# A change to a kernel

A Trainium2 kernel in raw Bass. Each change is traced through the code before it is run; then its result is given, and at the end why.

## The inputs

From the reference program:

~~~python
D_MODEL = 1024
BATCH = 1
SEQ = 1024
DEPTH = 2
DEC_BATCH = 8
DEC_SEQ = 8
PAST_LEN = 8192
PAGE_SIZE = 128
HEAD_DIM = 64
A_WIDTH = D_MODEL // 4
B_WIDTH = D_MODEL // 2
C_WIDTH = D_MODEL - A_WIDTH - B_WIDTH
A_HEADS = A_WIDTH // HEAD_DIM
B_HEADS = B_WIDTH // HEAD_DIM
B_KV_HEADS = B_HEADS // 2
C_HEADS = C_WIDTH // HEAD_DIM
MIX_WIDTH = A_WIDTH + B_WIDTH + C_WIDTH
IDX_HEADS = 8
IDX_DIM = 64
TOPK_MAX = 256
Q_BLOCK = 128
ROT_DIM = HEAD_DIM // 4
ROPE_THETA = 500000.0
MLSTM_CHUNK = 64
DECAY_LORA = 64
AAA_LORA = 64
GATE_LORA = 128
RWKV_LN_EPS = 64e-5
NORM_EPS = 1e-6
D_FF = ((8 * D_MODEL + 767) // 768) * 256
A_SPLITS = (A_WIDTH, A_WIDTH, A_WIDTH, A_WIDTH, 2 * A_HEADS)
B_SPLITS = (B_WIDTH, B_KV_HEADS * HEAD_DIM, B_KV_HEADS * HEAD_DIM,
            IDX_HEADS * IDX_DIM, IDX_DIM, IDX_HEADS)
C_SPLITS = (C_WIDTH, C_WIDTH, C_WIDTH, DECAY_LORA, AAA_LORA, GATE_LORA)
A_PROJ = sum(A_SPLITS)
B_PROJ = sum(B_SPLITS)
C_PROJ = sum(C_SPLITS)
~~~

The reference program's inputs, by name, type and shape:

~~~text
x_prompt: float32 [1, 1024, 1024]
x_sample: float32 [8, 8, 1024]
cache_k: float32 [2, 640, 128, 4, 64]
cache_v: float32 [2, 640, 128, 4, 64]
cache_idx_k: float32 [2, 640, 128, 64]
state_mlstm_C: float32 [2, 8, 4, 64, 64]
state_mlstm_n: float32 [2, 8, 4, 64]
state_mlstm_m: float32 [2, 8, 4]
state_rwkv_shift: float32 [2, 8, 1024]
state_rwkv_S: float32 [2, 8, 4, 64, 64]
page_table: int32 [8, 64]
norm_mix: float32 [2, 1024]
w_in: float32 [2, 1024, 3664]
mlstm_gate_b: float32 [2, 8]
mlstm_norm: float32 [2, 256]
rwkv_mu: float32 [2, 1024]
rwkv_w0: float32 [2, 256]
rwkv_w2: float32 [2, 64, 256]
rwkv_a0: float32 [2, 256]
rwkv_a2: float32 [2, 64, 256]
rwkv_g2: float32 [2, 128, 256]
rwkv_k_k: float32 [2, 256]
rwkv_k_a: float32 [2, 256]
rwkv_r_k: float32 [2, 4, 64]
rwkv_ln_w: float32 [2, 256]
rwkv_ln_b: float32 [2, 256]
w_out: float32 [2, 1024, 1024]
norm_ffn: float32 [2, 1024]
w_gate: float32 [2, 1024, 2816]
w_up: float32 [2, 1024, 2816]
w_down: float32 [2, 2816, 1024]
norm_final: float32 [1024]
~~~

## The kernel

This version passes the check below. Parts that the changes do not touch are left out, as marked.

~~~python
from contextlib import ExitStack
import math
import numpy as np
import concourse.bass as bass
from concourse import mybir
F32 = mybir.dt.float32
U32 = mybir.dt.uint32
I32 = mybir.dt.int32
ALU = mybir.AluOpType
ACT = mybir.ActivationFunctionType
AX = mybir.AxisListType.X
P = 128
D = 1024
KT = D // P
SEQ = 1024
DEPTH = 2
DB = 8
DT = 8
NS = DB * DT
# ... lines 20 to 22 left out
HD = 64
AH = 4
AW = 256
BW = 512
BH = 8
KVH = 4
CH = 4
# ... lines 30 to 34 left out
PAST = NPAGES * PAGE
HALF = PAST // 2
# ... lines 37 to 51 left out
NEG = -1e30
CHUNK = 64
class Stage:
# ... lines 55 to 60 left out
    def sb(self, name, shape, dt=F32):
        return self.ctx.enter_context(self.nc.sbuf_tensor(name, shape, dt, allow_name_mangling=True))
    def ps(self, name, shape):
        return self.ctx.enter_context(self.nc.psum_tensor(name, shape, F32, allow_name_mangling=True))
    def sem(self, name):
        s = self.nc.alloc_semaphore(name=f"{name}_{self.nc.next_id()}")
        self.sems.append(s)
        return s
# ... lines 69 to 79 left out
        self.eng, self.sem, self.n = eng, sem, 0
# ... lines 81 to 93 left out
def stage_project(nc, l, io, sc, const):
    with Stage(nc) as st:
# ... lines 96 to 103 left out
        rt = st.sb("rt", [P, 3, 12, 16])
# ... lines 105 to 107 left out
        pt = [st.ps(f"pt{i}", [P, 4, P]) for i in range(3)]
# ... lines 109 to 111 left out
            def _(sp):
                for k in range(KT):
                    sp.dma_start(w[:, k, :], layer(io["w_in"], l)[k * P:(k + 1) * P, :]).then_inc(w_loaded, 16)
                sp.dma_start(g[:, :], all_rows(layer(io["norm_mix"], l)[0, :])).then_inc(w_loaded, 16)
                sp.wait_ge(w_loaded, 16 * (KT + 1))
        st.close_sems()
        with nc.Fori(0, TILES) as i:
# ... lines 119 to 126 left out
            chain_s = st.sem("dve_chain")
# ... lines 128 to 130 left out
            stored = st.sem("stored")
            with nc.Block() as block:
# ... lines 133 to 155 left out
                def _(act):
                    act.wait_ge(x_loaded, 32)
                    act.activation(sq[:, :], x[:, :], ACT.Square, accum_out=stat[:, 0:1]).then_inc(sumsq, 1)
                    act.wait_ge(sumsq, 1)
                    act.activation(stat[:, 1:2], stat[:, 0:1], ACT.Sqrt, bias=const["eps"][:, 0:1], scale=1.0 / D).then_inc(root, 1)
                    for n, (c0, cw) in enumerate(PROJ_CHUNKS):
                        act.wait_ge(chunk_done, n + 1)
                        act.activation(pr[:, c0:c0 + cw], pp[n % 4][:, 0:cw], ACT.Copy).then_inc(chunk_out, 1)
# ... lines 164 to 197 left out
                def _(pe):
                    ident = const["ident"][:, :]
# ... lines 200 to 223 left out
        with nc.Block() as block:
            @block.sync
            def _(sp):
# ... lines 227 to 229 left out
                S = SEQ
# ... lines 231 to 240 left out
def stage_mlstm(nc, l, io, sc, const):
    H1 = HD + 1
    def group(seqs, W, tiles, row0, tag):
        G, L = seqs, W // seqs
        with Stage(nc) as st:
# ... lines 246 to 258 left out
            dg = st.sb("dec_diag", [AH, AH, G])
            decb = st.sb("dec_b", [HD, AH, G])
            r = st.sb("rows", [AH, 4, W])
# ... lines 262 to 265 left out
            S = st.sb("scores", [P, AH, W])
# ... lines 267 to 285 left out
            pS = st.ps("p_scores", [P, 512])
# ... lines 287 to 290 left out
            ident = const["ident"]
            loaded = st.sem("loaded")
# ... lines 293 to 335 left out
            def body(i):
                S_ = st.sem
# ... lines 338 to 340 left out
                E_r, s_p, s_r, v_r, in_p, it_p = S_("decay_ready"), S_("s_psum"), S_("s_ready"), S_("v_ready"), S_("intra"), S_("inter")
                kw_r, st_p, chain_s, ms_r, rt_r, og_e, y_r, stored = S_("kw_ready"), S_("state_psum"), S_("dve_chain"), S_("ms"), S_("root"), S_("og_exp"), S_("y_ready"), S_("stored")
# ... lines 343 to 345 left out
                    def _(sp):
                        rr = i * P + row0
                        sp.dma_start(a[:, :], rows_at(sc["pa"], rr)).then_inc(a_loaded, 16)
                        sp.wait_ge(y_r, 1)
                        sp.dma_start(sc["y"][bass.ds(rr, W), 0:AW], og[0:W, 1, :]).then_inc(stored, 16)
                        sp.wait_ge(stored, 16)
# ... lines 352 to 449 left out
                            dve.tensor_tensor_scan(b[:, s], const["ones"][0:AH, 0:L], fr[:, 3, s], 0.0, ALU.mult, ALU.add)
# ... lines 451 to 515 left out
            stored = st.sem("stored")
# ... lines 517 to 529 left out
                def _(dve):
                    for bb in range(G):
                        dve.wait_ge(turned, bb + 1)
                        dve.tensor_copy(nat[:, bb, :, :].rearrange("p h k -> p (h k)"), pC[bb % 2][0:HD, 0:2 * P]).then_inc(copied, 1)
                    dve.wait_ge(turned, G + 1)
                    dve.tensor_copy(nn[:, :].rearrange("p (a k) -> p a k", k=HD), pq[0:G, 0:4, 0:HD]).then_inc(copied, 1)
# ... lines 536 to 546 left out
def stage_rwkv(nc, l, io, sc, const):
    def group(seqs, W, tiles, row0, tag):
# ... lines 549 to 554 left out
        with Stage(nc) as st:
# ... lines 556 to 583 left out
            X = st.sb("X", [P, CH, W])
# ... lines 585 to 587 left out
            U = st.sb("U", [P, CH, HD])
# ... lines 589 to 597 left out
            ident = const["ident"]
            masks = const["masks"]
# ... lines 600 to 605 left out
            loaded = st.sem("loaded")
            zeroed = st.sem("zeroed")
# ... lines 608 to 645 left out
            def body(i):
                S_ = st.sem
# ... lines 648 to 652 left out
                var_r, std_r, y_r, stored, chain_s, msk_r = (S_(n) for n in ("var", "std", "y_ready", "stored", "dve_chain", "masked"))
                with nc.Block() as block:
                    @block.sync
                    def _(sp):
                        rr = i * P + row0
                        sp.dma_start(x[:, :], rows_at(sc["pc"], rr)).then_inc(x_loaded, 16)
                        sp.dma_start(pv[:, :], rows_at(sc["prev"], rr)).then_inc(x_loaded, 16)
                        sp.wait_ge(y_r, 1)
                        sp.dma_start(sc["y"][bass.ds(rr, W), AW + BW:D], yq[0:W, :, :].rearrange("p h d -> p (h d)")).then_inc(stored, 16)
                        sp.wait_ge(stored, 16)
# ... lines 663 to 897 left out
            stored = st.sem("stored")
            with nc.Block() as block:
                @block.tensor
                def _(pe):
                    for bb in range(NG):
                        if bb >= 2:
                            pe.wait_ge(copied, bb - 1)
                        for k in range(CH):
                            ins = pe.transpose(bk[bb % 2][0:HD, k * HD:(k + 1) * HD], ST[:, k, bb, :], ident[0:HD, 0:HD])
                        ins.then_inc(turned, 1)
                @block.vector
                def _(dve):
                    for bb in range(NG):
                        dve.wait_ge(turned, bb + 1)
                        dve.tensor_copy(nat[:, bb, :, :], hv(bk[bb % 2], HD)).then_inc(copied, 1)
                @block.sync
                def _(sp):
                    sp.wait_ge(copied, NG)
                    for bb in range(NG):
                        sp.dma_start(layer(io[tag + "_rwkv_S"], l)[bb].rearrange("h v k -> v h k"), nat[:, bb]).then_inc(stored, 16)
                    sp.wait_ge(stored, 16 * NG)
    group(1, P, NT, 0, "p")
    group(DB, NS, 1, SEQ, "s")
def stage_prompt_dsa(nc, l, io, sc, const):
    STRUCK = -3e38
    with Stage(nc) as st:
# ... lines 924 to 926 left out
        qT = st.sb("qT", [P, 4, P])
# ... lines 928 to 931 left out
        bias = st.sb("sel_bias", [P, SEQ])
# ... lines 933 to 936 left out
        mx = st.sb("mx", [P, 4, BH])
        o = st.sb("o", [P, BH, HD])
        ps = [st.ps(f"ps{b}", [P, 2, 512]) for b in range(2)]
        pt = st.ps("pt", [P, 2, 4, P])
        po = [st.ps(f"po{b}", [P, 512]) for b in range(2)]
        ident = const["ident"]
        loaded = st.sem("loaded")
        with nc.Block() as block:
            @block.sync
            def _(sp):
                sp.dma_start(kT[:, :, :], sc["kT"][:, :, 0:SEQ].rearrange("a p n -> p a n")).then_inc(loaded, 16)
                sp.dma_start(ikT[:, :], sc["ikT"][:, 0:SEQ]).then_inc(loaded, 16)
                sp.dma_start(v[:, :, :], sc["v"][0:SEQ, :].rearrange("(t p) n -> p t n", p=P)).then_inc(loaded, 16)
                sp.wait_ge(loaded, 48)
        st.close_sems()
        def tile(i):
# ... lines 953 to 955 left out
            q_loaded, idx_p, idx_r, idx_used, sel_r = (st.sem(n) for n in ("q_loaded", "idx_psum", "idx_relu", "idx_added", "selected"))
            s_p, s_r, mx_r, p_r, pt_p, pt_a, pt_d, o_p, o_r, stored, chain_s = (st.sem(n) for n in (
# ... lines 958 to 1042 left out
                        chain(dve.tensor_tensor(acc[:, N - P:N], acc[:, N - P:N], const["masks"][:, CAUSAL_QK, :], ALU.add))
# ... lines 1044 to 1049 left out
                        chain(dve.tensor_copy(bias[:, N - P:N], const["masks"][:, CAUSAL_QK, :]))
# ... lines 1051 to 1074 left out
OFFS = 16
RUNS = PAGE // OFFS
SUB = 4
GT_ = HALF // P
STRUCK_OUT = -3e38
def stage_sample_index(nc, l, io, sc, const):
    table = io["cache_idx_k"].rearrange("l n (c o) d -> (l n c) (o d)", o=OFFS)
    with Stage(nc) as st:
        ik = [st.sb(f"ik{n}", [P, OFFS * HD]) for n in range(4)]
        idx = st.sb("idx", [P, 4], U32)
# ... lines 1085 to 1088 left out
        kt = [st.sb(f"ikT{b}", [P, 4, P]) for b in range(2)]
        rl = [st.sb(f"relu{b}", [P, 512]) for b in range(2)]
        rown = st.sb("row_new", [DT, NS])
        rows = st.sb("row", [DT, 2, HALF])
        pt = [st.ps(f"pt{b}", [P, 4, P]) for b in range(2)]
        pi = [st.ps(f"pi{b}", [P, 512]) for b in range(2)]
        pw = [st.ps(f"pw{b}", [DT, 2, 512]) for b in range(2)]
        ident = const["ident"]
        zeroed = st.sem("zeroed")
        chain_s = st.sem("dve_chain")
        loaded = st.sem("loaded")
# ... lines 1100 to 1102 left out
            def _(sp):
                sp.dma_start(pages[:, :], io["pages"]).then_inc(loaded, 16)
                sp.dma_start(ikn[:, :], sc["ikT"][0:HD, SEQ:SEQ + NS]).then_inc(loaded, 16)
                sp.wait_ge(loaded, 32)
# ... lines 1107 to 1115 left out
                    dve.tensor_scalar(const["runs"][:, :, j], pf[:, :], const["sub"][:, j:j + 1], None, ALU.add)
                chain(dve.tensor_scalar(const["lbase"][:, :], const["lbase"][:, :], float(io["cache_k"].shape[1] * RUNS), None, ALU.add))
        st.close_sems()
        with nc.Fori(0, DB) as b:
# ... lines 1120 to 1122 left out
            got = [got0, got1, got2, got3]
            with nc.Block() as block:
                @block.gpsimd
                def _(pool):
                    pool.wait_ge(idx_r, 1)
                    for n in range(4):
                        pool.indirect_dma_start(ik[n][:, :], None, table, bass.IndirectOffsetOnAxis(ap=idx[:, n:n + 1], axis=0)).then_inc(got[n], 16)
                @block.sync
                def _(sp):
                    c = bass.ds(b * DT + SEQ, DT)
                    with nc.allow_non_contiguous_dma(reason="a few words"):
                        for o2 in range(2):
                            for e in range(2):
                                for j in range(4):
                                    sp.dma_start(iq[HD * o2:HD * o2 + HD, o2, 2 * j + e, :], sc["iqT"][j, HD * e:HD * e + HD, c]).then_inc(q_loaded, 16)
                            for h in range(IH):
                                r = HD * o2 + DT * h
                                sp.dma_start(iwc[r:r + DT, 0:1], sc["iw"][c, h:h + 1]).then_inc(q_loaded, 16)
                    sp.wait_ge(w_r, 16)
                    sp.wait_ge(nw_r, 1)
                    for f in range(2):
                        sp.dma_start(sc["score"][bass.ds(b * DT + f * NS, DT), :], rows[:, f, :]).then_inc(stored, 16)
                    sp.dma_start(sc["score_new"][bass.ds(b * DT, DT), :], rown[:, :]).then_inc(stored, 16)
                    sp.wait_ge(stored, 48)
                @block.tensor
                def _(pe):
                    pe.wait_ge(q_loaded, 16 * 32)
                    pe.matmul(pi[0][0:HD, 0:NS], iq[0:HD, 0, :, :].rearrange("p h t -> p (h t)"), ikn[:, :], start=True, stop=True).then_inc(n_p, 1)
# ... lines 1151 to 1154 left out
                    def turn(m):
                        if m % 2 == 0:
                            pe.wait_ge(got[m // 2], 16)
# ... lines 1158 to 1162 left out
                        ins.then_inc(kt_p, 1)
                    def score(m):
# ... lines 1165 to 1167 left out
                        pe.matmul(pi[m % 2][:, :], iq[:, :, :, :].rearrange("p a h t -> p (a h t)"), kt[m % 2][:, :, :], start=True, stop=True).then_inc(i_p, 1)
# ... lines 1169 to 1185 left out
                def _(act):
                    act.wait_ge(n_p, 1)
# ... lines 1188 to 1196 left out
                def _(dve):
                    chain = Chain(dve, chain_s)
                    dve.tensor_copy(idx[:, :], const["runs"][:, bass.ds(b * 2, 2), :].rearrange("p f j -> p (f j)")).then_inc(idx_r, 1)
                    dve.wait_ge(q_loaded, 16 * 32)
                    chain(dve.tensor_scalar(iwc[:, 1:2], iwc[:, 0:1], IH ** -0.5, None, ALU.mult))
                    dve.tensor_scalar(pk[:, :, :].rearrange("p a t -> p (a t)"), const["masks"][:, PICK, 0:2 * DT], iwc[:, 1:2], None, ALU.mult).then_inc(pk_r, 1)
                    dve.wait_ge(nw_p, 1)
                    dve.tensor_copy(rown[:, :], pw[0][:, 0, 0:NS]).then_inc(nw_r, 1)
                    def copy_kt(m):
                        dve.wait_ge(kt_p, m + 1)
                        if m >= 2:
                            dve.wait_ge(i_p, m - 1)
                        dve.tensor_copy(kt[m % 2][:, :, :], pt[m % 2][:, :, :]).then_inc(kt_r, 1)
                    def place(m):
                        f, j, hi = m // 4, m // 2 % 2, m % 2
                        dve.wait_ge(w_p, m + 1)
                        for o2 in range(2):
                            dst = rows[:, f, :].rearrange("p (g j c o k q) -> p j o k q g c", g=32, j=2, c=SUB, o=2, k=4)[:, j, hi, :, o2, :, :]
# ... lines 1215 to 1224 left out
def stage_sample_select(nc, l, io, sc, const):
    with Stage(nc) as st:
        s = st.sb("s", [P, HALF])
        wk = st.sb("work", [P, HALF])
        eq = st.sb("eq", [P, HALF])
        ones = st.sb("ones_row", [P, HALF])
# ... lines 1231 to 1237 left out
        bn = st.sb("bias_new", [NS, NS])
        loaded, cand_r, moved, merged, spread, sel_r, stored, chain_s, new_r = (st.sem(n) for n in (
            "loaded", "cand_ready", "moved", "merged", "spread", "sel_ready", "stored", "dve_chain", "new_ready"))
        with nc.Block() as block:
            @block.sync
            def _(sp):
# ... lines 1244 to 1253 left out
                sp.dma_start(sc["bias_new"], bn[:, :]).then_inc(stored, 16)
                sp.wait_ge(sel_r, 2)
                for j in range(2):
                    sp.dma_start(sc["bias"][:, j * HALF // 2:(j + 1) * HALF // 2], wk[:, j * HALF // 2:(j + 1) * HALF // 2]).then_inc(stored, 16)
                sp.wait_ge(stored, 48)
            @block.vector
            def _(dve):
                chain = Chain(dve, chain_s)
                dve.memset(ones[:, :], 1.0)
# ... lines 1263 to 1271 left out
                chain(dve.tensor_tensor(cm[:, 2 * TOPK:], cm[:, 2 * TOPK:], const["masks"][0:NS, CAUSAL_QK8, 0:NS], ALU.add))
# ... lines 1273 to 1276 left out
                dve.tensor_scalar(bn[:, :], cw[:, 2 * TOPK:], STRUCK_OUT / 2, NEG, ALU.is_gt, ALU.mult).then_inc(new_r, 1)
                for f in range(2):
                    c = slice(f * TOPK, (f + 1) * TOPK)
                    dve.tensor_copy(cnt[:, 2 * f:2 * f + 1], top[:, 7:8])
                    chain(dve.tensor_scalar(tmp[:, :], cw[:, c], STRUCK_OUT / 2, 0.0, ALU.is_lt, ALU.add, accum_out=cnt[:, 4:5]))
                    chain(dve.tensor_scalar(tmp[:, :], cm[:, c], top[:, 7:8], 0.0, ALU.is_gt, ALU.add, accum_out=cnt[:, 5:6]))
                    chain(dve.tensor_tensor(cnt[:, 2 * f + 1:2 * f + 2], cnt[:, 4:5], cnt[:, 5:6], ALU.subtract))
                dve.tensor_copy(tmp[:, 0:1], cnt[:, 0:1]).then_inc(merged, 1)
                dve.wait_ge(spread, 32)
                chain(dve.tensor_scalar(eq[:, :], s[:, :], thr[:, 0:1], None, ALU.is_equal))
                chain(dve.tensor_tensor_scan(wk[:, :], ones[:, :], eq[:, :], 0.0, ALU.mult, ALU.add))
                chain(dve.scalar_tensor_tensor(out=eq[:, :], in0=wk[:, :], scalar=thr[:, 1:2], in1=eq[:, :], op0=ALU.is_le, op1=ALU.mult))
                chain(dve.scalar_tensor_tensor(out=eq[:, :], in0=s[:, :], scalar=thr[:, 0:1], in1=eq[:, :], op0=ALU.is_gt, op1=ALU.add))
                for j in range(2):
                    src = eq[:, :].rearrange("p (g j c o) -> p j o g c", g=32, j=2, c=SUB)[:, j]
                    dst = wk[:, j * HALF // 2:(j + 1) * HALF // 2].rearrange("p (o g c) -> p o g c", o=OFFS, g=32)
                    dve.tensor_scalar(dst, src, -1.0, -NEG, ALU.add, ALU.mult).then_inc(sel_r, 1)
def stage_sample_attend(nc, l, io, sc, const):
    tk = io["cache_k"].rearrange("l n (c o) h d -> (l n c) (o h d)", o=OFFS)
    tv = io["cache_v"].rearrange("l n (c o) h d -> (l n c) (o h d)", o=OFFS)
# ... lines 1297 to 1466 stand in the diff
        w = st.sb("w_out", [P, KT, D])
        g = st.sb("g_ffn", [P, D])
        x = st.sb("x_tile", [P, D])
        y = st.sb("y_tile", [P, D])
        xn = st.sb("xn", [P, D])
        sq = st.sb("sq", [P, D])
        yT = st.sb("yT", [P, KT, P])
        nT = st.sb("nT", [P, KT, P])
        stat = st.sb("stat", [P, 4])
        pm = [st.ps(f"pm{i}", [P, 512]) for i in range(2)]
        pt = [st.ps(f"pt{i}", [P, 4, P]) for i in range(4)]
        w_loaded = st.sem("w_loaded")
        with nc.Block() as block:
            @block.sync
            def _(sp):
                for k in range(KT):
                    sp.dma_start(w[:, k, :], layer(io["w_out"], l)[k * P:(k + 1) * P, :]).then_inc(w_loaded, 16)
                sp.dma_start(g[:, :], all_rows(layer(io["norm_ffn"], l)[0, :])).then_inc(w_loaded, 16)
                sp.wait_ge(w_loaded, 16 * (KT + 1))
        st.close_sems()
        with nc.Fori(0, TILES) as i:
# ... lines 1488 to 1495 left out
            chain_s = st.sem("dve_chain")
# ... lines 1497 to 1499 left out
            stored = st.sem("stored")
            with nc.Block() as block:
                @block.sync
                def _(sp):
# ... lines 1504 to 1509 left out
                    sp.dma_start(sc["nT"][:, :, bass.ds(r, P)], nT[:, :, :]).then_inc(stored, 16)
                    sp.wait_ge(stored, 32)
                @block.tensor
                def _(pe):
                    ident = const["ident"][:, :]
                    pe.wait_ge(y_loaded, 16)
                    for k in range(KT):
                        ins = pe.transpose(pt[k // 4][:, k % 4, :], y[:, k * P:(k + 1) * P], ident)
# ... lines 1518 to 1520 left out
                    for n in range(2):
                        for k in range(KT):
                            ins = pe.matmul(pm[n][:, :], yT[:, k, :], w[:, k, n * 512:(n + 1) * 512],
# ... lines 1524 to 1526 left out
                    for k in range(KT):
                        ins = pe.transpose(pt[2 + k // 4][:, k % 4, :], xn[:, k * P:(k + 1) * P], ident)
# ... lines 1529 to 1531 left out
                def _(act):
                    act.wait_ge(yT_psum, 2)
                    act.activation(yT[:, 4:8, :], pt[1][:, :, :], ACT.Copy).then_inc(yT_ready, 1)
# ... lines 1535 to 1537 left out
                    act.activation(stat[:, 1:2], stat[:, 0:1], ACT.Sqrt, bias=const["eps"][:, 0:1], scale=1.0 / D).then_inc(root, 1)
                    act.wait_ge(nT_psum, 2)
                    act.activation(nT[:, 4:8, :], pt[3][:, :, :], ACT.Copy).then_inc(nT_ready, 1)
                @block.vector
                def _(dve):
                    chain = Chain(dve, chain_s)
                    dve.wait_ge(yT_psum, 1)
                    dve.tensor_copy(yT[:, 0:4, :], pt[0][:, :, :]).then_inc(yT_ready, 1)
                    dve.wait_ge(x_loaded, 16)
                    for n in range(2):
                        dve.wait_ge(mixed, n + 1)
                        c = slice(n * 512, (n + 1) * 512)
                        dve.tensor_tensor(x[:, c], pm[n][:, :], x[:, c], ALU.add).then_inc(x_new, 1)
                    dve.wait_ge(root, 1)
                    chain(dve.reciprocal(stat[:, 2:3], stat[:, 1:2]))
# ... lines 1553 to 1556 left out
                    dve.tensor_copy(nT[:, 0:4, :], pt[2][:, :, :]).then_inc(nT_ready, 1)
            st.close_sems()
FF_COLS = ((0, 512), (512, 512), (1024, 128))
def stage_ffn_up(nc, l, io, sc, const):
    with Stage(nc) as st:
# ... lines 1562 to 1567 left out
        pg = [st.ps(f"pg{i}", [P, 512]) for i in range(3)]
        pu = [st.ps(f"pu{i}", [P, 512]) for i in range(3)]
        def weights(which, f):
            return layer(io[which], l)[:, bass.ds(f * P, P)].rearrange("(k p) n -> p k n", p=P)
        loaded = st.sem("loaded")
        with nc.Block() as block:
            @block.sync
            def _(sp):
                sp.dma_start(nT[:, :, :], sc["nT"]).then_inc(loaded, 16)
                for k, which in enumerate(("w_gate", "w_up")):
                    sp.dma_start(wb[0][:, k, :, :], weights(which, 0)).then_inc(loaded, 16)
                sp.wait_ge(loaded, 48)
        st.close_sems()
        with nc.Fori(0, FT - 1, 2) as f:
# ... lines 1582 to 1588 left out
            chain_s = st.sem("dve_chain")
            stored = st.sem("stored")
            with nc.Block() as block:
                @block.sync
                def _(sp):
# ... lines 1594 to 1598 left out
                    for b in range(2):
                        sp.wait_ge(hid, 3 * (b + 1))
                        sp.dma_start(sc["hT"][bass.ds(f + b, 1), :, :].rearrange("o p n -> (o p) n"), h[b][:, :]).then_inc(stored, 16)
# ... lines 1602 to 1640 left out
def stage_ffn_down(nc, l, io, sc, const):
    with Stage(nc) as st:
# ... lines 1643 to 1645 left out
        pm = [st.ps(f"pm{i}", [P, 512]) for i in range(2)]
        loaded = st.sem("loaded")
# ... lines 1648 to 1650 left out
            def _(sp):
                sp.dma_start(h[0][:, :, :], hT[:, :, 0:P]).then_inc(loaded, 16)
                for k in range(0, FT, 2):
                    sp.dma_start(w[:, k:k + 2, :], layer(io["w_down"], l)[k * P:(k + 2) * P, :].rearrange("(k p) n -> p k n", p=P)).then_inc(loaded, 16)
                sp.wait_ge(loaded, 16 * (1 + FT // 2))
# ... lines 1656 to 1661 left out
            stored = st.sem("stored")
# ... lines 1663 to 1675 left out
                def _(pe):
                    for n in range(2):
                        for k in range(FT):
                            ins = pe.matmul(pm[n][:, :], h[b][:, k, :], w[:, k, n * 512:(n + 1) * 512],
                                            start=(k == 0), stop=(k == FT - 1))
                        ins.then_inc(down, 1)
                @block.vector
                def _(dve):
                    dve.wait_ge(x_loaded, 16)
                    for n in range(2):
                        dve.wait_ge(down, n + 1)
                        c = slice(n * 512, (n + 1) * 512)
                        dve.tensor_tensor(x[:, c], pm[n][:, :], x[:, c], ALU.add).then_inc(x_new, 1)
# ... lines 1689 to 1693 left out
def stage_final(nc, io, sc, const):
    with Stage(nc) as st:
# ... lines 1696 to 1699 left out
        def body(i, rows, out):
# ... lines 1701 to 1703 left out
            chain_s = st.sem("dve_chain")
            normed = st.sem("normed")
            stored = st.sem("stored")
            with nc.Block() as block:
                @block.sync
                def _(sp):
                    sp.dma_start(x[:, :], rows_at(sc["x"], i * P)).then_inc(x_loaded, 16)
                    sp.dma_start(g[:, :], all_rows(io["norm_final"])).then_inc(x_loaded, 16)
                    sp.wait_ge(normed, 1)
                    sp.dma_start(out, sq[0:rows, :]).then_inc(stored, 16)
                    sp.wait_ge(stored, 16)
                @block.scalar
                def _(act):
                    act.wait_ge(x_loaded, 32)
                    act.activation(sq[:, :], x[:, :], ACT.Square, accum_out=stat[:, 0:1]).then_inc(sumsq, 1)
                    act.wait_ge(sumsq, 1)
                    act.activation(stat[:, 1:2], stat[:, 0:1], ACT.Sqrt, bias=const["eps"][:, 0:1], scale=1.0 / D).then_inc(root, 1)
                @block.vector
                def _(dve):
                    chain = Chain(dve, chain_s)
                    dve.wait_ge(root, 1)
                    chain(dve.reciprocal(stat[:, 2:3], stat[:, 1:2]))
                    dve.scalar_tensor_tensor(out=sq[:, :], in0=x[:, :], scalar=stat[:, 2:3], in1=g[:, :],
                                             op0=ALU.mult, op1=ALU.mult).then_inc(normed, 1)
# ... lines 1728 to 1748 left out
            def _(dve):
                dve.memset(const["zeros"][:, :], 0.0).then_inc(made, 1)
                dve.memset(const["eps"][:, :], EPS).then_inc(filled, 1)
                dve.memset(const["ones"][:, :], 1.0).then_inc(filled, 1)
                dve.memset(const["lneps"][:, :], LN_EPS).then_inc(filled, 1)
                dve.memset(const["lbase"][:, :], 0.0).then_inc(filled, 1)
# ... lines 1755 to 1765 left out
def build(nc, io):
    sc = {}
# ... lines 1768 to 1773 left out
        sc[name] = nc.dram_tensor("scratch_" + name, shape, F32).ap()
    with ExitStack() as ctx:
        const = {}
# ... lines 1777 to 1781 left out
        const["runs"] = ctx.enter_context(nc.sbuf_tensor("c_runs", [P, 2 * DB, 2], U32))
# ... lines 1783 to 1833 left out
KV_OF = 25
# ... lines 1835 to 1855 left out
~~~

## The check

Each version is built for the chip and then run in the instruction-level simulator with its race detector on. The run must end, and the outputs must be finite and agree with the reference within bounds. A version can fail by a data race, a semaphore race, a deadlock, NaN or inf, wrong values, a read of memory that it has not written, or a refusal by the build. The simulator fills memory that was never written with NaN and refuses most reads of bytes that still belong to an earlier tile.

## Change 1, to the kernel above

~~~diff
--- before.py
+++ after.py
@@ -1297,170 +1297,262 @@
     KW = KVH * HD
     NR = BH * DT
     NTL = 2 * GT_ + 1
-    RING = 6
+    RING = 7
+    U = 4
+    STEPS = GT_
+    order = [("k", 0)]
+    for u in range(U):
+        order += [("k", u + 1)] * (u + 1 < U) + [("v", u)]
+    gathers = [(kind, u, n) for kind, u in order for n in range(4)]
+    number = {g: k for k, g in enumerate(gathers)}
     with Stage(nc) as st:
         ring = [st.sb(f"kv{n}", [P, OFFS * KW]) for n in range(RING)]
-        idx = st.sb("idx", [P, 4], U32)
-        bl = st.sb("bias_rows", [DT, 2, HALF])
-        bnl = st.sb("bias_new", [DT, NS])
-        bT = st.sb("biasT", [P, NTL, DT])
-        q = st.sb("q_diag", [P, 2, 2, 2, DT])
+        idx = st.sb("idx", [P, U, 4], U32)
+        bT = st.sb("biasT", [P, 2 * GT_, NS])
+        bnT = st.sb("biasT_new", [NS, NS])
+        qs = st.sb("q_all", [P, 4, NS])
+        q = [st.sb(f"q_diag{b}", [P, 2, 2, 2, DT]) for b in range(2)]
         kn = st.sb("k_new", [P, 2, NS])
         vn = st.sb("v_new", [NS, KW])
         kt = [st.sb(f"kT{b}", [P, 4, P]) for b in range(2)]
-        S = st.sb("S", [P, NTL, NR])
+        S = [st.sb(f"S{b}", [P, NTL, NR]) for b in range(2)]
         mx = st.sb("mx", [P, NR])
         mr = st.sb("mx_row", [NR, 4])
         dg = st.sb("diag", [NR, NR])
         dsum = st.sb("dsum", [P, NR])
         om = st.sb("o_masked", [NR, KVH, HD])
+        osum = st.sb("o_sum", [NR, HD])
         o = st.sb("o", [NR, 2, HD])
         pt = [st.ps(f"pt{b}", [P, 4, P]) for b in range(2)]
         pS = [st.ps(f"pS{b}", [P, 8, NR]) for b in range(2)]
-        pb = st.ps("pb", [P, 2 * GT_, DT])
-        pm = st.ps("pm", [P, 512])
-        po = st.ps("po", [NR, KVH, HD])
+        pn = st.ps("pn", [P, 512])
+        px = st.ps("px", [P, 512])
+        po = [st.ps(f"po{b}", [NR, KVH, HD]) for b in range(2)]
         ident = const["ident"]
         loaded = st.sem("loaded")
         zeroed = st.sem("zeroed")
+        b_loaded = st.sem("bias_loaded")
+        b_p = st.sem("bias_psum")
+        b_r = st.sem("bias_ready")
+        rows = S[0][:, 0:2 * GT_, :].rearrange("p n r -> p (n r)")
         with nc.Block() as block:
             @block.sync
             def _(sp):
+                sp.dma_start(rows, sc["bias"]).then_inc(b_loaded, 16)
+                sp.dma_start(S[1][0:NS, 0, :], sc["bias_new"]).then_inc(b_loaded, 16)
                 sp.dma_start(kn[:, :, :], sc["kT"][:, :, SEQ:SEQ + NS].rearrange("a p n -> p a n")).then_inc(loaded, 16)
+                sp.dma_start(qs[:, :, :], sc["qT"][:, :, SEQ:SEQ + NS].rearrange("a p n -> p a n")).then_inc(loaded, 16)
                 sp.dma_start(vn[:, :], sc["v"][SEQ:SEQ + NS, :]).then_inc(loaded, 16)
-                sp.wait_ge(loaded, 32)
+                sp.wait_ge(loaded, 48)
+            @block.tensor
+            def _(pe):
+                pe.wait_ge(b_loaded, 32)
+                for n in range(GT_):
+                    if n % 4 == 0 and n >= 8:
+                        pe.wait_ge(b_r, n // 4 - 1)
+                    ins = pe.transpose(pt[n // 4 % 2][:, n % 4, :], rows[:, n * P:(n + 1) * P], ident[:, :])
+                    if n % 4 == 3:
+                        ins.then_inc(b_p, 1)
+                pe.transpose(pn[0:NS, 0:NS], S[1][0:NS, 0, :], ident[0:NS, 0:NS]).then_inc(b_p, 1)
             @block.vector
             def _(dve):
-                dve.memset(q[:, :, :, :, :], 0.0).then_inc(zeroed, 1)
+                dve.memset(q[0][:, :, :, :, :], 0.0).then_inc(zeroed, 1)
+                dve.memset(q[1][:, :, :, :, :], 0.0).then_inc(zeroed, 1)
+                for n in range(GT_ // 4):
+                    dve.wait_ge(b_p, n + 1)
+                    for f in range(2):
+                        ins = dve.tensor_copy(bT[:, f * GT_ + 4 * n:f * GT_ + 4 * n + 4, :], pt[n % 2][:, :, f * NS:(f + 1) * NS])
+                    ins.then_inc(b_r, 1)
+                dve.wait_ge(b_p, GT_ // 4 + 1)
+                dve.tensor_copy(bnT[:, :], pn[0:NS, 0:NS]).then_inc(b_r, 1)
         st.close_sems()
-        with nc.Fori(0, DB) as b:
-            (idx_r, q_loaded, b_loaded, kt_p, kt_d, kt_c, s_p, s_r, b_p, b_r, n_p, mx_r, mxT_p, mr_r, nm_p, sub_r, e_r, den_r, den_p, o_p, o_m, y_r, stored, chain_s, b_pn, dg_r) = (st.sem(n) for n in (
-                "idx_ready", "q_loaded", "bias_loaded", "kT_psum", "kT_even", "kT_odd", "s_psum", "s_ready", "bias_psum", "bias_ready", "new_psum", "mx_ready", "mxT_psum",
-                "mx_row_ready", "nm_psum", "sub_ready", "exp_ready", "den_ready", "den_psum", "o_psum", "o_masked", "y_ready", "stored", "dve_chain", "bias_new_psum", "diag_ready"))
-            def place_scores(dve, bank):
-                dve.wait_ge(s_p, 4 * (bank + 1))
-                dve.tensor_tensor(S[:, 8 * bank:8 * bank + 8, :].rearrange("p n (r t) -> p n r t", t=DT),
-                                  pS[bank % 2][:, :, :].rearrange("p n (r t) -> p n r t", t=DT),
-                                  bT[:, 8 * bank:8 * bank + 8, :].unsqueeze(2).to_broadcast([P, 8, BH, DT]), ALU.add).then_inc(s_r, 1)
-            got = [st.sem(f"got{n}") for n in range(8)]
+        with nc.Fori(0, DB - U + 1, U) as b:
+            (idx_r, q_r, kt_p, kt_d, kt_c, s_p, s_r, sn_r, n_p, mx_r, mxT_p, dg_r, nm_p, sub_r, e_r, den_r, den_p, den_u, v_u, o_p, y_r, stored, chain_s) = (st.sem(n) for n in (
+                "idx_ready", "q_ready", "kT_psum", "kT_even", "kT_odd", "s_psum", "s_ready", "s_new_ready", "new_psum", "mx_ready", "mxT_psum", "diag_ready",
+                "nm_psum", "sub_ready", "exp_ready", "den_ready", "den_psum", "den_used", "v_used", "o_psum", "y_ready", "stored", "dve_chain"))
+            got = [st.sem(f"got{n}") for n in range(RING)]
+            def arrived(eng, g):
+                eng.wait_ge(got[g % RING], 16 * (g // RING + 1))
             with nc.Block() as block:
                 @block.gpsimd
                 def _(pool):
                     pool.wait_ge(idx_r, 1)
-                    for n in range(8):
-                        if n >= RING:
-                            pool.wait_ge(kt_p, 8 * (n - RING + 1))
-                        t = tk if n < 4 else tv
-                        pool.indirect_dma_start(ring[n % RING][:, :], None, t, bass.IndirectOffsetOnAxis(ap=idx[:, n % 4:n % 4 + 1], axis=0)).then_inc(got[n], 16)
+                    for g, (kind, u, n) in enumerate(gathers):
+                        if g >= RING:
+                            kind0, u0, n0 = gathers[g - RING]
+                            if kind0 == "k":
+                                pool.wait_ge(kt_p, STEPS * u0 + 8 * (n0 + 1))
+                            else:
+                                pool.wait_ge(v_u, 4 * u0 + n0 + 1)
+                        pool.indirect_dma_start(ring[g % RING][:, :], None, tk if kind == "k" else tv,
+                                                bass.IndirectOffsetOnAxis(ap=idx[:, u, n:n + 1], axis=0)).then_inc(got[g % RING], 16)
                 @block.sync
                 def _(sp):
-                    c = bass.ds(b * DT + SEQ, DT)
-                    for f in range(2):
-                        sp.dma_start(bl[:, f, :], sc["bias"][bass.ds(b * DT + f * NS, DT), :]).then_inc(b_loaded, 16)
-                    sp.dma_start(bnl[:, :], sc["bias_new"][bass.ds(b * DT, DT), :]).then_inc(b_loaded, 16)
-                    with nc.allow_non_contiguous_dma(reason="a few words"):
-                        for e in range(2):
-                            for a in range(2):
-                                for g in range(2):
-                                    sp.dma_start(q[HD * e:HD * e + HD, a, e, g, :], sc["qT"][a * 2 + g, HD * e:HD * e + HD, c]).then_inc(q_loaded, 16)
-                    sp.wait_ge(y_r, 1)
-                    for h in range(BH):
-                        sp.dma_start(sc["y"][c, AW + h * HD:AW + (h + 1) * HD], o[h * DT:(h + 1) * DT, 1, :]).then_inc(stored, 16)
-                    sp.wait_ge(stored, 16 * BH)
+                    for u in range(U):
+                        c = bass.ds((b + u) * DT + SEQ, DT)
+                        sp.wait_ge(y_r, u + 1)
+                        for h in range(BH):
+                            sp.dma_start(sc["y"][c, AW + h * HD:AW + (h + 1) * HD], o[h * DT:(h + 1) * DT, u % 2, :]).then_inc(stored, 16)
+                    sp.wait_ge(stored, 16 * BH * U)
                 @block.tensor
                 def _(pe):
-                    pe.wait_ge(b_loaded, 48)
-                    for n in range(2 * GT_):
-                        ins = pe.transpose(pb[:, n, :], bl[:, n // GT_, n % GT_ * P:(n % GT_ + 1) * P], ident[0:DT, 0:DT])
-                    ins.then_inc(b_p, 1)
-                    pe.transpose(pm[0:NS, 0:DT], bnl[:, :], ident[0:DT, 0:DT]).then_inc(b_pn, 1)
-                    pe.wait_ge(q_loaded, 128)
-                    pe.wait_ge(b_r, 2)
-                    qd = lambda a: q[:, a, :, :, :].rearrange("p e g t -> p (e g t)")
-                    for a in range(2):
-                        ins = pe.matmul(pm[0:NS, 64 + 32 * a:96 + 32 * a], kn[:, a, :], qd(a), start=True, stop=True)
-                    ins.then_inc(n_p, 1)
-                    def turn(m):
-                        n = m // 8
+                    qd = lambda u, a: q[u % 2][:, a, :, :, :].rearrange("p e g t -> p (e g t)")
+                    def turn(u, m):
+                        M = STEPS * u + m
+                        g = number[("k", u, m // 8)]
                         if m % 8 == 0:
-                            pe.wait_ge(got[n], 16)
-                        if m >= 2:
-                            pe.wait_ge(kt_c if m % 2 else kt_d, m // 2)
+                            arrived(pe, g)
+                        if M >= 2:
+                            pe.wait_ge(kt_c if M % 2 else kt_d, M // 2)
                         for k in range(4):
                             r = (m % 8 * 2) * KW + k * P
-                            ins = pe.transpose(pt[m % 2][:, k, :], ring[n][:, r:r + P], ident[:, :])
+                            ins = pe.transpose(pt[M % 2][:, k, :], ring[g % RING][:, r:r + P], ident[:, :])
                         ins.then_inc(kt_p, 1)
-                    turn(0)
-                    for m in range(32):
-                        if m + 1 < 32:
-                            turn(m + 1)
-                        pe.wait_ge(kt_c if m % 2 else kt_d, m // 2 + 1)
-                        bank = m // 4
-                        if m % 4 == 0 and bank >= 2:
-                            pe.wait_ge(s_r, bank - 1)
-                        for k in range(4):
-                            ins = pe.matmul(pS[bank % 2][:, m % 4 * 2 + k // 2, 32 * (k % 2):32 * (k % 2) + 32], kt[m % 2][:, k, :], qd(k % 2), start=True, stop=True)
-                        ins.then_inc(s_p, 1)
-                    pe.wait_ge(mx_r, 1)
-                    pe.transpose(pm[0:NR, 128:256], mx[:, :], ident[:, :]).then_inc(mxT_p, 1)
-                    pe.wait_ge(dg_r, 1)
-                    pe.matmul(pm[:, 256:256 + NR], const["ones"][0:NR, :], dg[:, :], start=True, stop=True).then_inc(nm_p, 1)
-                    pe.wait_ge(e_r, 1)
-                    for n in range(2 * GT_):
-                        if n % OFFS == 0:
-                            pe.wait_ge(got[4 + n // OFFS], 16)
-                        pe.matmul(po[:, :, :].rearrange("p k d -> p (k d)"), S[:, n, :], ring[(4 + n // OFFS) % RING][:, n % OFFS * KW:(n % OFFS + 1) * KW],
-                                  start=(n == 0), stop=False)
-                    pe.matmul(po[:, :, :].rearrange("p k d -> p (k d)"), S[0:NS, NTL - 1, :], vn[:, :], start=False, stop=True).then_inc(o_p, 1)
-                    pe.wait_ge(den_r, 1)
-                    pe.matmul(pm[0:NR, 400:401], dsum[:, :], const["ones"][:, 0:1], start=True, stop=True).then_inc(den_p, 1)
+                    def values(u):
+                        pe.wait_ge(e_r, u + 1)
+                        out = po[u % 2][:, :, :].rearrange("p k d -> p (k d)")
+                        if u >= 2:
+                            pe.wait_ge(y_r, u - 1)
+                        for n in range(2 * GT_):
+                            g = number[("v", u, n // OFFS)]
+                            if n % OFFS == 0:
+                                arrived(pe, g)
+                            ins = pe.matmul(out, S[u % 2][:, n, :], ring[g % RING][:, n % OFFS * KW:(n % OFFS + 1) * KW], start=(n == 0), stop=False)
+                            if n % OFFS == OFFS - 1:
+                                ins.then_inc(v_u, 1)
+                        pe.matmul(out, S[u % 2][0:NS, NTL - 1, :], vn[:, :], start=False, stop=True).then_inc(o_p, 1)
+                        pe.wait_ge(den_r, u + 1)
+                        pe.matmul(px[0:NR, 400:401], dsum[:, :], const["ones"][:, 0:1], start=True, stop=True).then_inc(den_p, 1)
+                    def turn_max(u):
+                        pe.wait_ge(mx_r, u + 1)
+                        if u:
+                            pe.wait_ge(den_u, u)
+                        pe.transpose(px[0:NR, 128:256], mx[:, :], ident[:, :]).then_inc(mxT_p, 1)
+                    def spread_max(u):
+                        pe.wait_ge(dg_r, u + 1)
+                        pe.matmul(px[:, 256:256 + NR], const["ones"][0:NR, :], dg[:, :], start=True, stop=True).then_inc(nm_p, 1)
+                    for u in range(U):
+                        turn(u, 0)
+                        pe.wait_ge(q_r, u + 1)
+                        if u:
+                            pe.wait_ge(sn_r, u)
+                        for a in range(2):
+                            ins = pe.matmul(pn[0:NS, 32 * a:32 * a + 32], kn[:, a, :], qd(u, a), start=True, stop=True)
+                        ins.then_inc(n_p, 1)
+                        for m in range(STEPS):
+                            M = STEPS * u + m
+                            if u and m == 4:
+                                turn_max(u - 1)
+                            if u and m == 8:
+                                spread_max(u - 1)
+                            if m + 1 < STEPS:
+                                turn(u, m + 1)
+                            pe.wait_ge(kt_c if M % 2 else kt_d, M // 2 + 1)
+                            bank = M // 4
+                            if m % 4 == 0 and bank >= 2:
+                                pe.wait_ge(s_r, bank - 1)
+                            for k in range(4):
+                                ins = pe.matmul(pS[bank % 2][:, m % 4 * 2 + k // 2, 32 * (k % 2):32 * (k % 2) + 32], kt[M % 2][:, k, :], qd(u, k % 2), start=True, stop=True)
+                            ins.then_inc(s_p, 1)
+                        if u:
+                            values(u - 1)
+                    turn_max(U - 1)
+                    spread_max(U - 1)
+                    values(U - 1)
                 @block.scalar
                 def _(act):
-                    for m in range(1, 32, 2):
-                        act.wait_ge(kt_p, m + 1)
-                        if m >= 3:
-                            act.wait_ge(s_p, m - 1)
-                        act.activation(kt[1][:, :, :], pt[1][:, :, :], ACT.Copy).then_inc(kt_c, 1)
-                    act.wait_ge(sub_r, 1)
-                    act.activation(S[:, :, :], S[:, :, :], ACT.Exp).then_inc(e_r, 1)
+                    def exps(u):
+                        act.wait_ge(sub_r, u + 1)
+                        act.activation(S[u % 2][:, :, :], S[u % 2][:, :, :], ACT.Exp).then_inc(e_r, 1)
+                    for u in range(U):
+                        for m in range(1, STEPS, 2):
+                            M = STEPS * u + m
+                            act.wait_ge(kt_p, M + 1)
+                            if M >= 3:
+                                act.wait_ge(s_p, M - 1)
+                            act.activation(kt[1][:, :, :], pt[1][:, :, :], ACT.Copy).then_inc(kt_c, 1)
+                            if u and m == 13:
+                                exps(u - 1)
+                    exps(U - 1)
                 @block.vector
                 def _(dve):
                     chain = Chain(dve, chain_s)
-                    dve.tensor_copy(idx[:, :], const["runs"][:, bass.ds(b * 2, 2), :].rearrange("p f j -> p (f j)")).then_inc(idx_r, 1)
-                    dve.memset(S[NS:P, NTL - 1, :], NEG)
-                    dve.wait_ge(b_p, 1)
-                    dve.tensor_copy(bT[:, 0:2 * GT_, :], pb[:, :, :]).then_inc(b_r, 1)
-                    dve.wait_ge(b_pn, 1)
-                    dve.tensor_copy(bT[0:NS, 2 * GT_, :], pm[0:NS, 0:DT]).then_inc(b_r, 1)
-                    dve.wait_ge(b_r, 2)
-                    dve.wait_ge(n_p, 1)
-                    chain(dve.tensor_tensor(S[0:NS, NTL - 1, :].rearrange("p (r t) -> p r t", t=DT), pm[0:NS, 64:128].rearrange("p (r t) -> p r t", t=DT),
-                                            bT[0:NS, 2 * GT_:2 * GT_ + 1, :].to_broadcast([NS, BH, DT]), ALU.add))
-                    for m in range(0, 32, 2):
-                        dve.wait_ge(kt_p, m + 1)
-                        if m >= 2:
-                            dve.wait_ge(s_p, m - 1)
-                        dve.tensor_copy(kt[0][:, :, :], pt[0][:, :, :]).then_inc(kt_d, 1)
-                        if m % 4 == 0 and m >= 4:
-                            place_scores(dve, m // 4 - 1)
-                    place_scores(dve, 7)
-                    dve.wait_ge(s_r, 8)
-                    dve.tensor_reduce(mx[:, :], S[:, :, :].rearrange("p n r -> p r n"), AX, ALU.max).then_inc(mx_r, 1)
-                    dve.wait_ge(mxT_p, 1)
-                    chain(dve.tensor_reduce(mr[:, 0:1], pm[0:NR, 128:256], AX, ALU.max))
-                    chain(dve.tensor_scalar(mr[:, 1:2], mr[:, 0:1], -HD ** -0.5, None, ALU.mult))
-                    dve.tensor_scalar(dg[:, :], ident[0:NR, 0:NR], mr[:, 1:2], None, ALU.mult).then_inc(dg_r, 1)
-                    dve.wait_ge(nm_p, 1)
-                    dve.scalar_tensor_tensor(out=S[:, :, :], in0=S[:, :, :], scalar=HD ** -0.5,
-                                             in1=pm[:, 256:256 + NR].unsqueeze(1).to_broadcast([P, NTL, NR]), op0=ALU.mult, op1=ALU.add).then_inc(sub_r, 1)
-                    dve.wait_ge(e_r, 1)
-                    dve.tensor_reduce(dsum[:, :], S[:, :, :].rearrange("p n r -> p r n"), AX, ALU.add).then_inc(den_r, 1)
-                    dve.wait_ge(den_p, 1)
-                    chain(dve.reciprocal(mr[:, 2:3], pm[0:NR, 400:401]))
-                    dve.wait_ge(o_p, 1)
-                    chain(dve.tensor_tensor(om[:, :, :], po[:, :, :], const["masks"][0:NR, KV_OF, 0:KVH].unsqueeze(2).to_broadcast([NR, KVH, HD]), ALU.mult))
-                    chain(dve.tensor_reduce(o[:, 0, :], om[:, :, :].rearrange("p k d -> p d k"), AX, ALU.add))
-                    dve.tensor_scalar(o[:, 1, :], o[:, 0, :], mr[:, 2:3], None, ALU.mult).then_inc(y_r, 1)
+                    rt = lambda ap: ap.rearrange("p (r t) -> p r t", t=DT)
+                    def place_scores(u, k):
+                        bank = STEPS // 4 * u + k
+                        dve.wait_ge(s_p, 4 * (bank + 1))
+                        dve.tensor_tensor(S[u % 2][:, 8 * k:8 * k + 8, :].rearrange("p n (r t) -> p n r t", t=DT),
+                                          pS[bank % 2][:, :, :].rearrange("p n (r t) -> p n r t", t=DT),
+                                          bT[:, 8 * k:8 * k + 8, bass.ds((b + u) * DT, DT)].unsqueeze(2).to_broadcast([P, 8, BH, DT]), ALU.add).then_inc(s_r, 1)
+                    def take_max(u):
+                        dve.wait_ge(s_r, STEPS // 4 * (u + 1))
+                        dve.wait_ge(sn_r, u + 1)
+                        dve.tensor_reduce(mx[:, :], S[u % 2][:, :, :].rearrange("p n r -> p r n"), AX, ALU.max).then_inc(mx_r, 1)
+                    def row_max(u):
+                        dve.wait_ge(mxT_p, u + 1)
+                        chain(dve.tensor_reduce(mr[:, 0:1], px[0:NR, 128:256], AX, ALU.max))
+                        chain(dve.tensor_scalar(mr[:, 1:2], mr[:, 0:1], -HD ** -0.5, None, ALU.mult))
+                        dve.tensor_scalar(dg[:, :], ident[0:NR, 0:NR], mr[:, 1:2], None, ALU.mult).then_inc(dg_r, 1)
+                    def subtract(u):
+                        dve.wait_ge(nm_p, u + 1)
+                        dve.scalar_tensor_tensor(out=S[u % 2][:, :, :], in0=S[u % 2][:, :, :], scalar=HD ** -0.5,
+                                                 in1=px[:, 256:256 + NR].unsqueeze(1).to_broadcast([P, NTL, NR]), op0=ALU.mult, op1=ALU.add).then_inc(sub_r, 1)
+                    def add_up(u):
+                        dve.wait_ge(e_r, u + 1)
+                        if u:
+                            dve.wait_ge(den_p, u)
+                        dve.tensor_reduce(dsum[:, :], S[u % 2][:, :, :].rearrange("p n r -> p r n"), AX, ALU.add).then_inc(den_r, 1)
+                    def finish(u):
+                        dve.wait_ge(den_p, u + 1)
+                        dve.reciprocal(mr[:, 2:3], px[0:NR, 400:401]).then_inc(den_u, 1)
+                        dve.wait_ge(den_u, u + 1)
+                        dve.wait_ge(o_p, u + 1)
+                        chain(dve.tensor_tensor(om[:, :, :], po[u % 2][:, :, :], const["masks"][0:NR, KV_OF, 0:KVH].unsqueeze(2).to_broadcast([NR, KVH, HD]), ALU.mult))
+                        chain(dve.tensor_reduce(osum[:, :], om[:, :, :].rearrange("p k d -> p d k"), AX, ALU.add))
+                        if u >= 2:
+                            dve.wait_ge(stored, 16 * BH * (u - 1))
+                        dve.tensor_scalar(o[:, u % 2, :], osum[:, :], mr[:, 2:3], None, ALU.mult).then_inc(y_r, 1)
+                    for u in range(U):
+                        ins = dve.tensor_copy(idx[:, u, :], const["runs"][:, bass.ds((b + u) * 2, 2), :].rearrange("p f j -> p (f j)"))
+                    ins.then_inc(idx_r, 1)
+                    for u in range(U):
+                        if u >= 2:
+                            dve.wait_ge(s_p, STEPS * (u - 1))
+                        for e in range(2):
+                            r = slice(HD * e, HD * e + HD)
+                            for a in range(2):
+                                ins = dve.tensor_copy(q[u % 2][r, a, e, :, :], qs[r, 2 * a:2 * a + 2, bass.ds((b + u) * DT, DT)])
+                        ins.then_inc(q_r, 1)
+                        if u >= 2:
+                            dve.wait_ge(o_p, u - 1)
+                        dve.memset(S[u % 2][NS:P, NTL - 1, :], NEG)
+                        dve.wait_ge(n_p, u + 1)
+                        dve.tensor_tensor(rt(S[u % 2][0:NS, NTL - 1, :]), rt(pn[0:NS, 0:NR]),
+                                          bnT[:, bass.ds((b + u) * DT, DT)].unsqueeze(1).to_broadcast([NS, BH, DT]), ALU.add).then_inc(sn_r, 1)
+                        for m in range(0, STEPS, 2):
+                            M = STEPS * u + m
+                            dve.wait_ge(kt_p, M + 1)
+                            if M >= 2:
+                                dve.wait_ge(s_p, M - 1)
+                            dve.tensor_copy(kt[0][:, :, :], pt[0][:, :, :]).then_inc(kt_d, 1)
+                            if m % 4 == 0 and m >= 4:
+                                place_scores(u, m // 4 - 1)
+                            if u and m == 2:
+                                take_max(u - 1)
+                            if u and m == 6:
+                                row_max(u - 1)
+                            if u and m == 10:
+                                subtract(u - 1)
+                            if u and m == 18:
+                                add_up(u - 1)
+                        place_scores(u, STEPS // 4 - 1)
+                        if u:
+                            finish(u - 1)
+                    take_max(U - 1)
+                    row_max(U - 1)
+                    subtract(U - 1)
+                    add_up(U - 1)
+                    finish(U - 1)
             st.close_sems()
 def stage_mix_out(nc, l, io, sc, const):
     with Stage(nc) as st:
~~~

### Trace

1. Hunks in order.
   - Constants: RING 6→7, U=4, STEPS=GT_. The `order`/`gathers`/`number` tables are new.
   - SBUF: `bl` and `bnl` go. `bT`, `bnT`, `qs` and `osum` are new or resized. `q` and `S` are doubled. `o` is now indexed by `u % 2`.
   - PSUM: `pn`, `px` and two `po` replace `pb`, `pm` and `po`.
   - Prologue: it loads all the bias through `S[0]` and `S[1]`, with `b_loaded`, `b_p` and `b_r`.
   - Loop: `Fori(0, DB - U + 1, U)`, four samples per block, with cumulative semaphores.
   - Engines: pool issues 32 gathers. Sync stores four samples. PE, ACT and DVE are software-pipelined, with u-1's softmax inside u's scores.

2. Space. Ring 7·16384=114688, `bT` 16384, `S` 2·16640=33280, `kt` 4096, and about 6 KB for the rest give about 174 KB per partition. The Trainium skill's SBUF page gives about 208 KiB usable. About 38 KB is left for constants, whose declarations are mostly left out. PSUM: `pt` 2 banks, `pS` 2, `pn` 1, `px` 1, `po` two of 1 KiB, so at most 8 banks.

3. Prologue. `rows` is 64·64=4096 words, matching bias rows of HALF. Transposes n=0..3 go to pt[0] and 4..7 to pt[1]. n=8 waits `b_r` 1 and n=28 waits 6. DVE group n reads `pt[n % 2]`, and `b_p` ends at 9 = `GT_ // 4 + 1`. Row f*64+s lands in `bT[:, f*GT_+n, s]`, the old layout. `bnT` is the transposed `bias_new`. PE waits `b_loaded` 32, which is the full total of two DMAs. The block end separates this use of `S` from the loop.

4. Queries. `q[u % 2][r, a, e, :, :]` is [64,2,8] from `qs[r, 2a:2a+2, ds]`, on the same partitions, and equals the old q[a,e,g] from qT[2a+g]. The off-diagonal zeros stay from the memset. At u=2 the overwrite waits `s_p` 32, when all of sample 0's score steps are done. At u=3 it waits 64.

5. Gathers. The order is k0 (0–3), k1 (4–7), v0 (8–11), k2 (12–15), v1 (16–19), k3 (20–23), v2, v3.
   - g=7 waits kt_p 8, g=11 waits 40 (k1 n0), and g=14 waits 64. g=15 reuses g=8's slot and waits `v_u` 1.
   - Could g=15 block? `values(0)` needs only g=8..11, already issued, and runs before k2's last tile is turned, so no cycle forms.
   - A slot's `got` is raised again only after its earlier gather was awaited and consumed, so 16*(g//7+1) is unambiguous.

6. Pipelined interlocks for u=1.
   - DVE m=2 raises mx_r, and PE m=4 transposes it. DVE m=6 raises dg_r, and PE m=8 spreads. DVE m=10 raises sub_r, ACT m=13 does the exp, and DVE m=18 raises den_r. Then come PE `values(0)` and DVE `finish(0)`.
   - DVE's copy at m=6 needs turn 6, issued at PE m=5. Its copy at m=10 needs turn 10, issued at PE m=9. Neither is behind a wait that needs DVE later. ACT 13 needs turn 13, issued at PE m=12.
   - The last sample runs the same sequence after the loop. No cycle appears.

7. PSUM hazards.
   - `px`: the transpose at `turn_max(u)` waits `den_u` u, so the reciprocal of u-1 has read it. Spread waits dg_r, after the row maximum's read. The denominator matmul follows e_r, hence after subtract's read.
   - `pn`: waits `sn_r`.
   - `pS` bank k waits `s_r` k-1, also across samples.
   - If the two `po` share a bank, does `values(u)` collide with DVE's read in `finish(u-1)`? `values(u)` waits e_r u+1, which needs subtract(u), issued on DVE after `finish(u-1)` with its chained read of `po`. That orders them.

8. SBUF reuse. `S[u % 2]` at u=2 waits `o_p` 1, after all of sample 0's matmuls. `add_up(0)` was earlier on DVE, its den_r had been awaited by PE before the matmul that raises `den_p`, and DVE waited `den_p` 1 in `finish(0)`. `dsum` waits `den_p` u. `mx` and `dg` rewrites come after waits on mxT_p and nm_p. `osum` is rewritten only after waits that depend on a later DVE instruction than its earlier reader.

9. Output buffer. DVE has `if u >= 2: dve.wait_ge(stored, 16 * BH * (u - 1))`, then writes `o[:, u % 2, :]`. Sync has `sp.wait_ge(y_r, u + 1)`, then eight stores, each `.then_inc(stored, 16)`. Its only wait on `stored` is after the loop, `sp.wait_ge(stored, 16 * BH * U)`.
   - u=0: y_r 1, and eight stores totalling 128 are issued from `o[:,0,:]`.
   - u=1: finish(1) gives y_r 2, and sync issues eight more from `o[:,1,:]` on the same semaphore, without having waited for 128.
   - u=2: DVE waits 128 and overwrites `o[:,0,:]`. Are those 128 only sample 0's? Sample 1's increments may also be in the count, for instance 7·16 from sample 0 plus 16 from sample 1.

10. Does something else close it? DVE issues finish(1) before finish(2), so sample 1's stores are free to run once y_r is 2. No line makes them wait for sample 0's. The Trainium skill's DMA page says completion is not FIFO per issuing engine, and that two in-flight DMAs sharing a semaphore can let a threshold pass before the earlier one has landed. u=3 repeats this: threshold 256 with sample 2's 128 in flight. So the wait can be met by different increments, and the read of `o[:,0,:]` is not strictly ordered with its overwrite.

11. By time, a full sample of scores (32 steps) lies between finish(1) and finish(2), so sample 0's stores have almost surely landed and values would come out right. The fault is one of ordering, visible to a race detector whatever the timing. Other DMA waits in the printed code either take the full total or use one semaphore per gather.

12. Weighing: arithmetic, space, bank use and the pipeline all close. The one open place is `stored`, a partial threshold over stores from two samples in flight. The ambiguous count is the root and would be met at the wait, before the dependent overwrite of `o`. A semaphore race is forecast, with a data race on `o` as the nearest alternative. A pass remains possible if same-queue stores are treated as ordered.

Verdict before the run: it fails with a semaphore race (chance of passing: 22 in 100).

### Result

The version failed with a semaphore race.

~~~text
SemaphoreRace: DVE (I-11289) waits for semaphore $121 stored_8428 >= 128, which can be met by SP (I-8575) (incremented it to 16), SP (I-8580) (incremented it to 32), SP (I-8585) (incremented it to 48), SP (I-8590) (incremented it to 64), SP (I-8595) (incremented it to 80), SP (I-8600) (incremented it to 96), SP (I-8605) (incremented it to 112), SP (I-8610) (incremented it to 128) and also by SP (I-8624) (incremented it to 144), SP (I-8629) (incremented it to 160), SP (I-8634) (incremented it to 176), SP (I-8639) (incremented it to 192), SP (I-8644) (incremented it to 208), SP (I-8649) (incremented it to 224), SP (I-8654) (incremented it to 240), SP (I-8659) (incremented it to 256): on hardware the wait may pass after either.
~~~

## Trying a fix

Steps 9 and 10 found this: the DVE wait for `stored_8428` at 128 is meant for sample 0's eight SP increments (16 to 128), yet sample 1's (144 to 256) may also meet it. Sync must hold back each sample's stores until the earlier total has arrived.

~~~diff
--- before.py
+++ after.py
@@ -1392,4 +1392,6 @@
                         c = bass.ds((b + u) * DT + SEQ, DT)
                         sp.wait_ge(y_r, u + 1)
+                        if u:
+                            sp.wait_ge(stored, 16 * BH * u)
                         for h in range(BH):
                             sp.dma_start(sc["y"][c, AW + h * HD:AW + (h + 1) * HD], o[h * DT:(h + 1) * DT, u % 2, :]).then_inc(stored, 16)
~~~

Sync now waits for 128, 256 and 384 before the stores of samples 1, 2 and 3, so every uncounted increment is ordered after the counted ones, and the DVE thresholds 128 and 256 become unambiguous. Sync waits only for stores already issued, so no cycle forms. No semaphore or memory is added. The remaining risk is a second fault that the first one hid in the long pipeline or the value path; its printed interlocks close on recounting. Chance of passing: 83 in 100.

The patched version passed the check.

The run confirms that both DVE thresholds are now unambiguous; the patched version was not run on a chip. The patch cures the fault but adds more order than needed. "each sample's stores" is too wide: sample 3's stores need no hold, since `y_r` 4 comes after the last DVE wait on `stored`. It gives up the overlap between consecutive samples' stores and keeps the rest of the change. The check reports no other fault in the patched version.

## Why change 1 failed

The deciding rule is in the Trainium skill's DMA page: in-flight DMAs that share a semaphore can carry it past an intermediate threshold before the earlier one has landed. An uncounted increment is safe if it is ordered after the wait, or after the increments which that wait counted. Before the change an iteration stored one sample, and sync's wait there was for the full total.

A chip is exposed too. By that page's rule a [8, 64] store likely uses k = 8 engines, so the sequencer posts 8 at once; sixteen stores post 128 without waiting for any data. A late store of sample 0 could then send sample 2's values. The scores of a whole sample run between `finish(1)` and `finish(2)`, which probably makes it rare; no run on a chip is shown.

The trace in hindsight. Steps 9 and 10 decided it.

Step 11 is false where it says the other DMA waits take the full total or "use one semaphore per gather". There are 32 gathers on RING = 7 semaphores, one per slot. They are safe because a slot's next gather is issued only after its former tile was awaited and read, as step 5 states. Step 11's "almost surely landed" is a guess about time that no run shows.

The result settles step 12's doubt whether stores on one queue count as ordered: for this wait's count on `stored` they do not. The patched version leaves the pipeline, gathers and PSUM lines of steps 3 to 8 unchanged, and it passed, so the simulator found no fault in them.

To carry over. Check each wait on a DMA semaphore below its full total, for instance where a loop iteration is unrolled and a buffer is doubled: if an increment that the wait does not count is ordered neither after the wait nor after the increments that it counts, the count does not say which DMAs have landed.
